# A change to a kernel

A Trainium2 kernel in raw Bass. Each change is traced through the code before it is run; then its result is given, and at the end why.

## The inputs

From the reference program:

~~~python
D_MODEL = 1024
BATCH = 1
SEQ = 256
DEPTH = 2
N_A_LAYERS = DEPTH // 2
N_B_LAYERS = DEPTH - N_A_LAYERS
N_DENSE = (DEPTH + 1) // 2
N_MOE = DEPTH // 2
D_RNN = D_MODEL
RNN_BLOCKS = 8
RNN_BLOCK_W = D_RNN // RNN_BLOCKS
CONV_W = 4
LRU_C = 8.0
HEAD_DIM = 64
N_Q_HEADS = D_MODEL // HEAD_DIM
N_KV_HEADS = 4
GROUP = N_Q_HEADS // N_KV_HEADS
WINDOW = 128
BLOCK = 128
ROPE_THETA = 10000.0
D_FF = 3 * D_MODEL
N_EXPERTS = 8
TOP_K = 2
D_FF_EXPERT = 7 * D_MODEL // 2
EPS = 1e-6
F32 = jnp.float32
kernel_name = "hybrid_rglru_yoco_swa_sink_moe"
~~~

The reference program's inputs, by name, type and shape:

~~~text
x: float32 [1, 256, 1024]
c: float32 [1, 1024]
positions: int32 [1, 256]
ada_w: float32 [2, 1024, 6144]
ada_b: float32 [2, 6144]
mix_norm: float32 [2, 1024]
ffn_norm: float32 [2, 1024]
a_w_in: float32 [1, 1024, 2048]
a_conv_w: float32 [1, 4, 1024]
a_conv_b: float32 [1, 1024]
a_gx_w: float32 [1, 8, 128, 128]
a_gx_b: float32 [1, 1024]
a_ga_w: float32 [1, 8, 128, 128]
a_ga_b: float32 [1, 1024]
a_lambda: float32 [1, 1024]
a_w_out: float32 [1, 1024, 1024]
kv_norm: float32 [1024]
kv_ada_w: float32 [1024, 2048]
kv_ada_b: float32 [2048]
w_kv: float32 [1024, 512]
k_norm: float32 [64]
b_w_q: float32 [1, 1024, 1024]
b_q_norm: float32 [1, 64]
b_sinks: float32 [1, 16]
b_w_o: float32 [1, 1024, 1024]
f_w_gu: float32 [1, 1024, 6144]
f_w_down: float32 [1, 3072, 1024]
m_router: float32 [1, 1024, 8]
m_w_gu: float32 [1, 8, 1024, 7168]
m_w_down: float32 [1, 8, 3584, 1024]
~~~

## The kernel

This version passes the check below. Parts that the changes do not touch are left out, as marked.

~~~python
import math
from contextlib import ExitStack
import concourse.bass as bass
from concourse import mybir
F32 = mybir.dt.float32
I32 = mybir.dt.int32
F32R = mybir.dt.float32r
BF16 = mybir.dt.bfloat16
ALU = mybir.AluOpType
ACT = mybir.ActivationFunctionType
AX = mybir.AxisListType
P = 128
D = 1024
SEQ = 256
KC = D // P
NB = SEQ // P
D_FF = 3 * D
FE = 7 * D // 2
E = 8
HD = 64
NH = D // HD
# ... lines 22 to 24 left out
CAP = 96
NBLK = -(-SEQ // CAP)
# ... lines 27 to 29 left out
UC = 512
PAIRS_DENSE = D_FF // (2 * P)
TB = 32
TBLKS = CAP // TB
SW = FE // 2
SUPERS = FE // SW
ROWS = SW // P
SEG = SW // 4
# ... lines 38 to 43 stand in the diff
SLOT_RANK = (0, 3, 4, 1, 5, 6, 2)
FEW = 3
CAP_FEW = 64
BLOCKS = [TBLKS] + [2 if r < FEW else TBLKS for r in SLOT_RANK]
ROW_PICK = 4
# ... lines 49 to 51 left out
class Signal:
    def __init__(self, sem):
        self.sem, self.n = sem, 0
    def up(self, ins):
        ins.then_inc(self.sem, 1)
        self.n += 1
def build(nc, x, c, positions, inv_freq, ada_w, ada_b, mix_norm, ffn_norm, a_w_in, a_conv_w, a_conv_b,
          a_gx_w, a_gx_b, a_ga_w, a_ga_b, a_lambda, a_w_out, kv_norm, kv_ada_w, kv_ada_b, w_kv,
          k_norm, b_w_q, b_q_norm, b_sinks, b_w_o, f_w_gu, f_w_down, m_router, m_w_gu, m_w_down, out):
    ctx = ExitStack()
    with ctx:
        def sb(name, shape, dt=F32):
            return ctx.enter_context(nc.sbuf_tensor(name, shape, dt))
        def sem(name):
            return ctx.enter_context(nc.semaphore(name))
        ring_all = sb("ring", [P, RING * SLOT])
        ring = [ring_all[:, i * SLOT:(i + 1) * SLOT] for i in range(RING)]
        xT = sb("xT", [P, KC, SEQ])
        A = sb("A", [P, KC, SEQ])
# ... lines 71 to 80 left out
        ones = sb("ones", [P, P])
        mean_w = sb("mean_w", [P, P])
        before = sb("before", [P, P], BF16)
        ones_b = sb("ones_b", [P, P], BF16)
        mask = sb("mask", [P, 3 * P])
        iota = sb("iota", [P, NBLK * CAP])
# ... lines 87 to 99 left out
        sinks = sb("sinks", [P, NH])
        half_pi = sb("half_pi", [P, 1])
        ssq = sb("ssq", [P, 2, 8])
        mx = sb("mx", [P, NH, 2])
        nm = sb("nm", [P, NH, 2])
        sm = sb("sm", [P, NH, 2])
        es = sb("es", [P, NH, 2])
        rt_w = sb("rt_w", [P, KC, E])
        rt = sb("rt", [P, 12, NB, E + 1])
        rts = sb("rts", [P, 8, NB])
# ... lines 110 to 116 left out
        bank = [psum[:, i, :] for i in range(8)]
        with ExitStack() as region:
            def shared(name, shape, dt=F32):
                return region.enter_context(nc.sbuf_tensor(name, shape, dt))
            H = shared("H", [P, KC, SEQ])
            G = shared("G", [P, KC, SEQ])
            B = shared("B", [P, KC, SEQ])
            C = shared("C", [P, KC, SEQ])
            Dd = shared("Dd", [P, KC, SEQ])
            dup = shared("dup", [P, 1024])
            spare = shared("spare", [P, 1024])
            rtmp = shared("rtmp", [P, UC])
            kT = shared("kT", [P, NKV, SEQ])
            vt = shared("vt", [P, NB, NKV * HD])
            sqb = shared("sqb", [P, 2, UC])
            qw = shared("qw", [P, 2, UC])
        with ExitStack() as region:
            dhi = shared("dhi", [P, WB, 1024], F32R)
            fh = shared("fh", [P, KC, SEQ], F32R)
            fl = shared("fl", [P, KC, SEQ], F32R)
            dlo = shared("dlo", [P, WB, 1024], F32R)
            gh = shared("gh", [P, 2, 2, SEQ], F32R)
            gl = shared("gl", [P, 2, 2, SEQ], F32R)
        with ExitStack() as region:
            xe = shared("xe", [P, 2, KC, CAP])
            sg = shared("sg", [P, 3, SEG])
            hs = shared("hs", [P, 3, SEG])
            hT = shared("hT", [P, 2, ROWS, CAP])
            y = shared("y", [P, D])
            acc = shared("acc", [P, NB, D])
            unshared = shared("unshared", [P, 256])
            late_acc = shared("late_acc", [P, 2, UC])
# ... lines 149 to 154 stand in the diff
            turned = shared("turned", [P, SEQ], F32R)
            y_hi = shared("y_hi", [P, D], F32R)
        ada_acc = lambda v: (sqb if v % 4 < 2 else qw)[:, v % 2, :]
        cpad = dup[:, 0:32 * KC].rearrange("p (k m) -> p k m", k=KC)
        cpad_late = spare[:, 768:1024].rearrange("p (k m) -> p k m", k=KC)
        iota_i = rtmp[:, 0:NBLK * CAP].bitcast(I32)
# ... lines 161 to 168 left out
        htok = A[:, :, :].rearrange("p k n -> p (k n)").rearrange("p (b n) -> p b n", b=NB)
# ... lines 170 to 174 left out
        row_ms, row_rms, row_rstd = mx[:, 0, :], mx[:, 1, :], mx[:, 2, :]
        g2row = xT[:, 0:4, :].rearrange("p k n -> p (k n)")
        orow = xT[:, 4:8, :].rearrange("p k n -> p (k n)")
        sel = mask[:, 0:NB * CAP].rearrange("p (b n) -> p b n", b=NB)
        selg = rms[:, 0:NB * CAP].rearrange("p (b n) -> p b n", b=NB)
        selT = rstd[0:CAP, :]
# ... lines 181 to 187 left out
        CB = P
        CB_FFN, CB_KVN, CB_CONVW, CB_CONVB, CB_GXB, CB_GAB, CB_LAM, CB_C = (
            CB, CB + 16, CB + 24, CB + 56, CB + 64, CB + 72, CB + 80, CB + 88)
        NB_ROWS = 96
        par_in = sem("par_in")
# ... lines 193 to 198 stand in the diff
        cols_ready = sem("cols_ready")
        x_tp = sem("x_tp")
        xb_full = sem("xb_full")
        gate_full = sem("gate_full")
        gate_free = sem("gate_free")
# ... lines 204 to 259 left out
        pv_mm = sem("pv_mm")
# ... lines 261 to 268 left out
        rt_a = sem("rt_a")
        rt_d = sem("rt_d")
# ... lines 271 to 273 left out
        ms_ready = sem("ms_ready")
        root_done = sem("root_done")
        rstd_ready = sem("rstd_ready")
        ht_done = sem("ht_done")
# ... lines 278 to 284 stand in the diff
        add_mm = sem("add_mm")
        added = sem("added")
        cpad_ready = sem("cpad_ready")
        late_mm = sem("late_mm")
        late_done = sem("late_done")
        g2_bias_in = sem("g2_bias_in")
        g2_mm = sem("g2_mm")
        g2_done = sem("g2_done")
# ... lines 293 to 295 left out
        y_ready = sem("y_ready")
# ... lines 297 to 305 left out
        unit_used = sem("unit_used")
        silu_ready = sem("silu_ready")
# ... lines 308 to 314 left out
        def moe_part(gu, down, kind, t, c):
            if kind == "d":
                rows_of = down[SW * t:SW * t + SW, :].rearrange("(p i) n -> p (i n)", p=P)
                return rows_of[:, SW * c:SW * c + SW]
            c0 = SW * t + (FE if kind == "u" else 0)
            return gu[c * P:(c + 1) * P, c0:c0 + SW]
        def job_raw(slot):
            return ring_all[:, SW * slot:SW * slot + SW]
        def job_pair(gu, down, kind, t, c, i):
            at = SW * (i % JOB_SLOTS)
            dst = ring_all[:, at:at + 2 * SW]
            if kind == "d":
                rows_of = down[SW * t:SW * t + SW, :].rearrange("(p i) n -> p (i n)", p=P)
                return dst, rows_of[:, SW * c:SW * c + 2 * SW]
            c0 = SW * t + (FE if kind == "u" else 0)
            return (dst.rearrange("p (k n) -> p k n", k=2),
                    gu[c * P:(c + 2) * P, c0:c0 + SW].rearrange("(k p) n -> p k n", p=P))
# ... lines 332 to 425 left out
        for t in range(PAIRS_DENSE):
            unit(("gu", t), gate_up_of(f_w_gu[0], D_FF, t), (dlo_ready, dense_steps.index((t, 3)) + 1))
            if t % 2:
                unit(("down", t // 2), down_of(f_w_down[0], t // 2), (dlo_ready, dense_steps.index((t, 5)) + 1))
# ... lines 430 to 439 left out
        U0 = len(units)
        full_at, sofar = [], [0] * RING
        for u in range(U0):
            s = (u - U0) % RING
# ... lines 444 to 461 stand in the diff
            return [last_use[U0 - RING + s] for s in range(first, last + 1)]
        acc_tasks = 6
        ACC_FREE_AT = {T: T // 2 + 1 for T in range(6)}
        def after(eng, sem, v):
# ... lines 466 to 469 left out
        def more_jobs(eng, job, **how):
# ... lines 471 to 473 left out
            with eng.If(most > CAP):
                with eng.Fori(0, E) as e:
                    n = eng.value_load(cnt_i[0:1, bass.ds(e, 1)], min_val=0, max_val=SEQ)
                    with eng.If(n > CAP):
                        for b in range(1, NBLK):
                            j = eng.snap(reg, min_val=E, max_val=E * NBLK)
                            job(j, e, b, **how)
                            eng.reg_add(reg, reg, 1)
        def dense_raw(t, part):
# ... lines 483 to 490 stand in the diff
        y_banks = psum[:, 6:8, :].rearrange("p b n -> p (b n)")
        listed = rank[:, 2, :, :]
        pieces = [(n, i) for i in range(2) for n in range(NB)]
        picked = lambda e, k: psum[:, 3 + k // 4, (k % 4) * CAP:(k % 4) * CAP + TB * BLOCKS[e]]
# ... lines 495 to 501 left out
        xrow_bank = lambda n, half: bank[((3, 1), (4, 5))[n][half]]
# ... lines 503 to 516 left out
        def _(sp):
            sp.dma_start(xin[:, 0:NB, :], x[0].rearrange("(b p) n -> p b n", p=P)).then_inc(x_in, 16)
            for dst, r, src in rows[:ROWS_ON_SP]:
                v = src.rearrange("(r n) -> r n", n=P)
                sp.dma_start(dst[r:r + v.shape[0], :], v).then_inc(par_in, 16)
            for u, parts in enumerate(units):
                s = full_at[u][0]
                if u >= RING:
                    sp.wait_ge(*last_use[u - RING])
                for dst, src in parts:
                    sp.dma_start(dst(ring[s]), src).then_inc(ring_full[s], 16)
                if u == RING - 1:
                    with nc.allow_non_contiguous_dma(reason="256 positions, one per partition"):
                        sp.dma_start(pos_i[:, :], positions[0].rearrange("(b p) -> p b", p=P)).then_inc(misc_in, 16)
                    sp.dma_start(inv_bc[:, :], inv_freq.to_broadcast([P, HD // 2])).then_inc(misc_in, 16)
                    sp.dma_start(kg[:, :], k_norm[None, :].to_broadcast([P, HD])).then_inc(misc_in, 16)
                    sp.dma_start(qg[:, :], b_q_norm.to_broadcast([P, HD])).then_inc(misc_in, 16)
                    sp.dma_start(sinks[:, :], b_sinks.to_broadcast([P, NH])).then_inc(misc_in, 16)
                    sp.dma_start(rt_w[:, :, :], m_router[0].rearrange("(k p) e -> p k e", p=P)).then_inc(misc_in, 16)
            taken = {FIRST: (m_w_gu[0][FIRST], m_w_down[0][FIRST])}
            def weights_of(e):
                if e not in taken:
                    if e == 1:
                        sp.wait_ge(order_ready, 1)
                    at = sp.value_load(order_i[0:1, e - 1:e], min_val=0, max_val=E - 1)
                    taken[e] = (m_w_gu[0][bass.ds(at, 1)].rearrange("o r n -> (o r) n"),
                                m_w_down[0][bass.ds(at, 1)].rearrange("o r n -> (o r) n"))
                return taken[e]
            for s, (kind, e, t) in enumerate(moe_sets):
                for c in range(PER_SET):
# ... lines 547 to 553 stand in the diff
                sp.dma_start(out[0][n * P:(n + 1) * P, cols_of_i], acc[:, n, cols_of_i]).then_inc(out_set, 16)
            sp.wait_ge(out_set, 16 * len(pieces))
            def job(j, e, blk=0):
                gu = m_w_gu[0][bass.ds(e, 1)].rearrange("o r n -> (o r) n")
                down = m_w_down[0][bass.ds(e, 1)].rearrange("o r n -> (o r) n")
                for s, (kind, _, t) in enumerate(job_sets):
                    for c in range(0, PER_SET, 2):
                        i = PER_SET * s + c
                        sp.wait_ge(unit_used, j * UNITS + (i - JOB_SLOTS + 2))
                        dst, src = job_pair(gu, down, kind, t, c, i)
                        sp.dma_start(dst, src).then_inc(unit_full[i % JOB_SLOTS], 16)
                for n in range(NB):
                    rows_n = out[0][n * P:(n + 1) * P, :]
                    if n:
                        sp.wait_ge(orow_out, j * 32 + (16 * n - 32 * E))
                    sp.dma_start(orow[:, :], rows_n).then_inc(orow_in, 16)
                    sp.wait_ge(orow_done, j * 4 + (2 * n + 2 - 4 * E))
                    sp.dma_start(rows_n, orow[:, :]).then_inc(orow_out, 16)
            sp.wait_ge(cnt_ready, 1)
            more_jobs(sp, job)
        @block.gpsimd
        def _(pool):
            made = Signal(consts)
# ... lines 577 to 581 left out
            do(nc.gpsimd.memset(ones[:, :], 1.0))
            do(nc.gpsimd.memset(mean_w[:, :], 1.0 / D))
            do(nc.gpsimd.memset(cpad[:, :, :], 0.0))
            do(nc.gpsimd.affine_select(out=ident[:, :], in_=ones[:, :], compare_op=ALU.is_equal, fill=0.0, base=0,
                                       pattern=[[-1, P]], channel_multiplier=1))
            do(nc.gpsimd.affine_select(out=sums[:, :], in_=ones[:, :], compare_op=ALU.is_gt, fill=0.0, base=0,
                                       pattern=[[1, P]], channel_multiplier=-1))
            do(nc.gpsimd.tensor_copy(before[:, :], sums[:, :]))
            do(nc.gpsimd.tensor_copy(ones_b[:, :], ones[:, :]))
# ... lines 591 to 595 left out
            do(nc.gpsimd.iota(iota_i[:, :], pattern=[[1, NBLK * CAP]], base=0, channel_multiplier=0))
# ... lines 597 to 601 left out
            for e in range(E):
                for n in range(NB):
                    nc.gpsimd.tensor_scalar(pick[:, n, e, :], iota[:, 0:CAP], listed[:, n, e:e + 1], None,
                                            ALU.is_equal).then_inc(pick_ready, 1)
        @block.scalar
        def _(act):
            step = Signal(act_step)
            def then(ins, signal=None):
                s = signal or step
                s.up(ins)
                act.wait_ge(s.sem, s.n)
# ... lines 613 to 661 left out
            def ada_copy(v):
# ... lines 663 to 665 left out
                nc.scalar.activation(sums[:, :], bank[2 + v % 2][:, 0:P], ACT.Copy).then_inc(ada_rowed, 1)
# ... lines 667 to 708 left out
            def dense_hi(n):
                t, part = dense_steps[n]
                if part == 0 or (part == 4 and t % 2 == 0):
                    slot, at = full_at[name_of[("gu", t) if part == 0 else ("down", t // 2)]]
                    act.wait_ge(ring_full[slot], at)
# ... lines 714 to 717 left out
                nc.scalar.activation(dhi[:, n % WB, :], dense_raw(t, part), ACT.Copy).then_inc(dhi_ready, 1)
# ... lines 719 to 721 left out
            for k in range(KC):
                act.wait_ge(fx_ready, k + 1)
                nc.scalar.activation(fh[:, k, :], A[:, k, :], ACT.Copy).then_inc(fh_ready, 1)
            for n, (t, part) in enumerate(dense_steps):
# ... lines 726 to 731 left out
                if (part == 0 and t) or (m == PAIRS_DENSE - 1 and part == 4):
                    act.wait_ge(dense_used, dense_steps.index((m, 3)) + 1)
# ... lines 734 to 736 left out
                if (part == 1 and t) or (m == PAIRS_DENSE - 1 and part == 4):
                    act.wait_ge(hid_done, m + 1)
                    nc.scalar.activation(gh[:, m % 2, :, :], silu[:, :, :], ACT.Copy).then_inc(gh_ready, 1)
# ... lines 740 to 778 left out
            ex, pt = Signal(exp_done), Signal(pT_evac)
            def exps(p):
                act.wait_ge(nm_done, p + 1)
                for j in range(2):
                    h = 2 * p + j
                    nc.scalar.activation(Pb[p % 3][:, j, 0:P], Pb[p % 3][:, j, 0:P], ACT.Exp, bias=nm[:, h, 0:1],
                                         accum_out=sm[:, h, 0:1])
                    nc.scalar.activation(Pb[p % 3][:, j, P:3 * P], Pb[p % 3][:, j, P:3 * P], ACT.Exp,
                                         bias=nm[:, h, 1:2], accum_out=sm[:, h, 1:2])
                act.wait_ge(es_set, p + 1)
                then(nc.scalar.activation(es[:, 2 * p:2 * p + 2, :], es[:, 2 * p:2 * p + 2, :], ACT.Exp), ex)
            def copy_p(p):
                act.wait_ge(pT_mm, p + 1)
                if p >= 2:
                    act.wait_ge(pv_mm, p - 1)
                then(nc.scalar.activation(PT[:, 2 * (p % 2):2 * (p % 2) + 2, :], psum[:, 4:6, 0:3 * P], ACT.Copy), pt)
            exps(0)
            copy_T(4)
            for p in range(NH // 2):
                if p + 1 < NH // 2:
                    exps(p + 1)
                if p == 1:
                    for at, v in enumerate((27, 26)):
                        act.wait_ge(late_mm, at + 1)
                        nc.scalar.activation(late_acc[:, v - 26, :], late_bank(v)[:, :], ACT.Copy).then_inc(late_done, 1)
# ... lines 804 to 810 left out
            xsq = Signal(xsq_done)
            for half in range(2):
                act.wait_ge(xrow_tp, half + 1)
                for n in range(NB):
                    then(nc.scalar.activation(squared, xrow_bank(n, half)[:, :], ACT.Square,
                                              accum_out=row_sq[:, n, half:half + 1]), xsq)
            act.wait_ge(ms_ready, 1)
            then(nc.scalar.activation(row_rms, row_ms, ACT.Sqrt, scale=1.0 / D, bias=eps[:, 0:1]), Signal(root_done))
            act.wait_ge(rstd_ready, 1)
            ht = Signal(ht_done)
            for half in range(2):
# ... lines 822 to 833 stand in the diff
                    for k in range(4 * i, 4 * i + 4):
                        ins = nc.scalar.activation(xe[:, 0, k, :], bank[6 + i][:, (k % 4) * CAP:(k % 4 + 1) * CAP],
                                                   ACT.Identity, scale=aff[:, 32 + k:33 + k], bias=mod[:, 88 + k:89 + k])
                    ins.then_inc(xe_ready, 1)
            def scale_rows(e):
                act.wait_ge(rows_mm, e)
                for k in range(KC):
                    ins = nc.scalar.activation(xe[:, e % 2, k, 0:TB * BLOCKS[e]], picked(e, k), ACT.Identity,
# ... lines 842 to 850 stand in the diff
                    half = slice(512 * i, 512 * i + 512)
                    act.wait_ge(y_ready, 2 * e + i + 1)
                    nc.scalar.activation(y_hi[0:n, half], y[0:n, half], ACT.Copy).then_inc(y_hi_ready, 1)
            def g2_bias():
                act.dma_start(g2row[:, :], ada_b[1][None, 5 * D:6 * D].to_broadcast([P, D])).then_inc(g2_bias_in, 16)
            def silu_few(q, g_end):
                act.wait_ge(unit_used, g_end)
                after(act, hs_ready, q)
                nc.scalar.activation(sg[:, 0:2, :], gate_banks[:, 0:2, 0:SEG], ACT.Silu).then_inc(silu_ready, 1)
            def silu_of(q, g_end):
                act.wait_ge(unit_used, g_end)
                after(act, hs_ready, q)
                nc.scalar.activation(sg[:, :, :], gate_banks[:, :, 0:SEG], ACT.Silu).then_inc(silu_ready, 1)
            def last_quarter(b, signal):
                return nc.scalar.activation(y[TB * b:TB * b + TB, 768:1024], y_banks[96:128, 256 * b:256 * b + 256],
                                            ACT.Copy).then_inc(signal, 1)
            def y_out(e):
                act.wait_ge(unit_used, used_up_to(moe_sets, "d", e, SUPERS - 1))
                after(act, add_mm, len(pieces) * e)
                if not three[e]:
                    nc.scalar.activation(y[0:CAP_FEW, 512:1024], y_banks[CAP_FEW:P, 0:512], ACT.Copy).then_inc(y_moved, 1)
                    return
# ... lines 873 to 878 stand in the diff
                    continue
                if t == SUPERS - 1 and e:
                    copy_turned(e - 1)
                    if e + 1 < E:
                        scale_rows(e + 1)
                    y_out(e - 1)
                    y_high(e - 1)
                (silu_of if three[e] else silu_few)(SUPERS * e + t, PER_SET * (s + 1))
                if t == SUPERS - 1 and e == 0:
# ... lines 888 to 894 stand in the diff
                    if kind == "g":
                        silu_of(j * SUPERS + t, j * UNITS + PER_SET * (s + 1))
                act.wait_ge(unit_used, j * UNITS + UNITS)
                nc.scalar.activation(y[0:CAP, 0:768], y_banks[0:CAP, 0:768], ACT.Copy).then_inc(y_plain, 1)
# ... lines 899 to 901 left out
                nc.scalar.activation(selT, bank[7][0:CAP, 0:SEQ], ACT.Copy).then_inc(selT_ready, 1)
# ... lines 903 to 905 left out
        def _(dve):
            step = Signal(dve_step)
            v_ = nc.vector
            def then(ins, signal=None):
                s = signal or step
                s.up(ins)
                dve.wait_ge(s.sem, s.n)
            dve.wait_ge(par_tp, 1)
            then(v_.tensor_copy(cols[:, 0:P + NB_ROWS], bank[5][:, 0:P + NB_ROWS]), Signal(cols_ready))
            xs = Signal(x_new)
# ... lines 916 to 919 left out
            ad, mr, rw = Signal(ada_done), Signal(mod_ready), Signal(router_w)
# ... lines 921 to 925 left out
            asum = Signal(ada_sum)
# ... lines 927 to 929 left out
            def ada_chunk(v, k):
                slot, at = full_at[name_of[("ada", v)]]
                w = ring[slot][:, 0:KC * UC].rearrange("p (k n) -> p k n", k=KC)[:, k, :]
                if k == 0:
                    if v >= 4:
                        dve.wait_ge(ada_mm, v - 3)
                    dve.wait_ge(ring_full[slot], at)
# ... lines 937 to 1005 left out
            def conv(k):
                half = side_bank(k // 2)[:, SEQ * (k % 2):SEQ * (k % 2) + SEQ]
# ... lines 1008 to 1191 left out
            def copy_o(p):
                dve.wait_ge(pv_mm, p + 1)
# ... lines 1194 to 1231 left out
            then(v_.tensor_tensor(mskb[:, :].rearrange("p (b e) -> p b e", b=NB), R(2), R(5), ALU.add),
                 Signal(mask_ready))
            then(v_.tensor_tensor(msk, R(2), R(5), ALU.add))
            then(v_.tensor_tensor(col(3), col(1), col(0), ALU.subtract), Signal(rt_d))
# ... lines 1236 to 1238 left out
            def counts_and_gates():
                then(v_.tensor_copy(counts, pos_bank[:, NB * E:NB * E + E]), Signal(counts_read))
                dve.wait_ge(rt_a, 1)
# ... lines 1242 to 1247 left out
            def select(g, e, blk):
                after(dve, xg_mm, g * 2)
                for n in range(NB):
                    ins = v_.tensor_scalar(sel[:, n, :], iota[:, blk * CAP:(blk + 1) * CAP],
# ... lines 1252 to 1254 left out
            def product(q, u_end):
                dve.wait_ge(unit_used, u_end)
                dve.wait_ge(silu_ready, q + 1)
                after(dve, hT_ready, q)
                v_.tensor_tensor(hs[:, :, :], sg[:, :, :], up_banks[:, :, 0:SEG], ALU.mult).then_inc(hs_ready, 1)
            def product_few(q, u_end):
                dve.wait_ge(unit_used, u_end)
                dve.wait_ge(silu_ready, q + 1)
                after(dve, hT_ready, q)
                v_.tensor_tensor(hs[:, 0:2, :], sg[:, 0:2, :], up_banks[:, 0:2, 0:SEG], ALU.mult).then_inc(hs_ready, 1)
            def turn_hidden(t, q):
                dve.wait_ge(hs_ready, q + 1)
                for g in range(4):
                    for j in range(TBLKS):
                        rows_, seg = (j, g) if g < TBLKS else (g, j)
                        ins = v_.transpose(hT[32 * g:32 * g + 32, t % 2, :, TB * j:TB * j + TB],
                                           hs[TB * rows_:TB * rows_ + TB, seg, :].rearrange("p (s i) -> p i s", i=ROWS))
                ins.then_inc(hT_ready, 1)
            def turn_few(t, q):
                dve.wait_ge(hs_ready, q + 1)
                for g in range(4):
                    for j in range(2):
                        r0 = CAP_FEW * (g // 2) + TB * j
                        ins = v_.transpose(hT[32 * g:32 * g + 32, t % 2, :, TB * j:TB * j + TB],
                                           hs[r0:r0 + TB, g % 2, :].rearrange("p (s i) -> p i s", i=ROWS))
                ins.then_inc(hT_ready, 1)
            def g2_out():
                dve.wait_ge(g2_mm, 1)
# ... lines 1283 to 1289 stand in the diff
                then(v_.tensor_scalar(of(1), msk, -float(SEQ), float(SEQ), ALU.mult, ALU.add))
                then(v_.tensor_tensor(of(0), of(1), pos, ALU.add))
            def orders():
                every = lambda ap: ap[:, None, :].to_broadcast([P, SORTED, SORTED])
# ... lines 1294 to 1299 left out
                then(v_.tensor_scalar(key[:, 1:E], place, float(FEW), float(CAP - CAP_FEW), ALU.is_lt, ALU.mult))
# ... lines 1301 to 1303 left out
                then(v_.tensor_reduce(rts[:, 7, 0:1], counts, AX.X, ALU.max))
                then(v_.tensor_copy(cnt_i[:, E:E + 1], rts[:, 7, 0:1]))
                then(v_.tensor_copy(cnt_i[:, 0:E], counts), Signal(cnt_ready))
# ... lines 1307 to 1309 left out
                then(v_.tensor_copy(order_i, place), Signal(order_ready))
# ... lines 1311 to 1316 left out
                then(v_.tensor_copy(listed[:, :, 0], rank[:, 0, :, 0]), Signal(rank_ready))
            def y_scale(e):
                dve.wait_ge(unit_used, used_up_to(moe_sets, "d", e, SUPERS - 1))
                after(dve, add_mm, len(pieces) * e)
                n, c = (CAP, 768) if three[e] else (CAP_FEW, 512)
                v_.tensor_tensor(y[0:n, 0:c], y_banks[0:n, 0:c], g2row[0:n, 0:c], ALU.mult).then_inc(y_ready, 1)
                dve.wait_ge(y_moved, y_moves[e + 1])
                v_.tensor_tensor(y[0:n, c:1024], y[0:n, c:1024], g2row[0:n, c:1024], ALU.mult).then_inc(y_ready, 1)
            def y_low(e):
                n = TB * BLOCKS[e]
                for i in range(2):
                    half = slice(512 * i, 512 * i + 512)
                    dve.wait_ge(y_hi_ready, 2 * e + i + 1)
                    v_.tensor_tensor(y_lo[0:n, half], y[0:n, half], y_hi[0:n, half].bitcast(F32),
# ... lines 1331 to 1337 stand in the diff
                    v_.scalar_tensor_tensor(out=part, in0=bank[3 + p][:, :], scalar=tg[:, n, e:e + 1], in1=part,
                                            op0=ALU.mult, op1=ALU.add).then_inc(added, 1)
            select(0, 0, 0)
            counts_and_gates()
# ... lines 1342 to 1349 stand in the diff
                elif kind == "u":
# ... lines 1351 to 1358 stand in the diff
                    add_rows(e - 1)
            def job(j, e, blk=0):
                select(j + (1 - E), e, blk)
                for b in range(NB):
                    ins = v_.tensor_scalar(selg[:, b, :], iota[:, blk * CAP:(blk + 1) * CAP],
# ... lines 1364 to 1366 left out
                for s, (kind, _, t) in enumerate(job_sets):
                    if kind == "u":
                        product(j * SUPERS + t, j * UNITS + PER_SET * (s + 1))
                        turn_hidden(t, j * SUPERS + t)
                for n in range(NB):
                    dve.wait_ge(orow_in, j * 32 + (16 * (n + 1) - 32 * E))
                    for i in range(2):
                        dve.wait_ge(back_mm, j * 4 + (2 * n + i + 1 - 4 * E))
                        half = slice(512 * i, 512 * i + 512)
                        then_x(v_.tensor_tensor(back, bank[(2, 3, 6, 7)[2 * n + i]][:, :], g2row[:, half], ALU.mult),
                               j * 4 + (2 * n + i + 1 - 4 * E))
                        v_.tensor_tensor(orow[:, half], orow[:, half], back, ALU.add).then_inc(orow_done, 1)
                        dve.wait_ge(orow_done, j * 4 + (2 * n + i + 1 - 4 * E))
                dve.wait_ge(orow_out, j * 32 + (32 - 32 * E))
            def then_x(ins, at):
                ins.then_inc(orow_mul, 1)
                dve.wait_ge(orow_mul, at)
            more_jobs(dve, job)
        @block.tensor
        def _(pe):
            mm = nc.tensor.matmul
            def transposed(dst, src, i=ident):
                return nc.tensor.transpose(dst, src, i)
            half_ones = ones[:, :].bitcast(BF16)[:, None, :].to_broadcast([P, 2, 2 * P])
            def keep_clock(b, times):
                for _ in range(times):
                    mm(b, ident[:, :].bitcast(BF16)[:, 0:P], half_ones, start=True, stop=True)
# ... lines 1394 to 1405 left out
            def arrived(name):
                s, at = full_at[name_of[name]]
                pe.wait_ge(ring_full[s], at)
# ... lines 1409 to 1548 left out
            for n, (t, part) in enumerate(dense_steps):
# ... lines 1550 to 1554 left out
                if part < 4:
                    for a in range(2):
# ... lines 1557 to 1559 left out
                        for c in range(4):
                            half, i = c // 2, c % 2
# ... lines 1562 to 1606 left out
            def scores(p):
                if p:
                    pe.wait_ge(sc_evac, p)
                pe.wait_ge(qkT_done, 4 if p < NH // 4 else 6)
# ... lines 1611 to 1628 left out
            def values(p):
# ... lines 1630 to 1642 left out
                last.then_inc(pv_mm, 1)
# ... lines 1644 to 1702 left out
            values(NH // 2 - 1)
            pe.wait_ge(sc_evac, NH // 2)
# ... lines 1705 to 1709 left out
            for i in range(4):
                pe.wait_ge(x_new, 12 + i + 1)
                for k in (2 * i, 2 * i + 1):
                    for n in range(NB):
                        last = transposed(xrow_bank(n, k // 4)[:, (k % 4) * P:(k % 4 + 1) * P],
# ... lines 1715 to 1718 left out
            for k in range(KC):
                for n in range(NB):
                    last = mm(bank[0][:, n * E:(n + 1) * E], xT[:, k, n * P:(n + 1) * P], rt_aff[:, k, :],
# ... lines 1722 to 1725 left out
            mm(pos_bank[:, 0:E], before[:, :], mskb[:, 0:E], start=True, stop=True)
            mm(pos_bank[:, E:2 * E], before[:, :], mskb[:, E:2 * E], start=True, stop=False)
            mm(pos_bank[:, E:2 * E], ones_b[:, :], mskb[:, 0:E], start=False, stop=True)
            mm(pos_bank[:, 2 * E:3 * E], ones_b[:, :], mskb[:, 0:E], start=True, stop=False)
            mm(pos_bank[:, 2 * E:3 * E], ones_b[:, :], mskb[:, E:2 * E], start=False, stop=True).then_inc(pos_mm, 1)
            keep_clock(bank[2][:, :], 3)
            pe.wait_ge(ht_done, 4)
            def gather(g):
                pe.wait_ge(sel_ready, g + 1)
                for k in range(KC):
                    for n in range(NB):
                        last = mm(bank[6 + k // 4][:, (k % 4) * CAP:(k % 4 + 1) * CAP],
                                  htok[:, n, k * P:(k + 1) * P], sel[:, n, :], start=n == 0, stop=n == NB - 1)
                    if k % 4 == 3:
# ... lines 1740 to 1747 stand in the diff
                pe.wait_ge(pick_ready, NB * E)
                for n in range(NB):
                    last = transposed(bank[5][0:rows_of, n * P:(n + 1) * P], pick[:, n, e, 0:rows_of], ident[:, :])
                last.then_inc(turn_mm, 1)
            def add_rows_of(e):
                rows_of = TB * BLOCKS[e]
                pe.wait_ge(turn_set, e + 1)
# ... lines 1755 to 1760 stand in the diff
                    mm(bank[3 + p][:, :], who, y_hi[0:rows_of, half], start=True, stop=False)
                    mm(bank[3 + p][:, :], who, y_lo[0:rows_of, half], start=False,
                       stop=True).then_inc(add_mm, 1)
            def pick_rows(e):
                pe.wait_ge(pick_ready, NB * (e + 1))
                for k in range(KC):
                    for n in range(NB):
                        last = mm(picked(e, k), htok[:, n, k * P:(k + 1) * P], pick[:, n, e, 0:TB * BLOCKS[e]],
                                  start=n == 0, stop=n == NB - 1)
                last.then_inc(rows_mm, 1)
            def in_step(banks, b, k, w, few=False):
                first, last = k == 0, k == KC - 1
                block = lambda n: xe[:, b, k, TB * n:TB * n + TB]
                for seg in range(2 if few else TBLKS):
                    for g in range(4):
                        if few:
                            n, c0 = g % 2, SEG * (2 * (g // 2) + seg)
                        else:
                            n, c0 = (g, SEG * seg) if g < TBLKS else (seg, SEG * g)
                        ins = mm(banks[TB * g:TB * g + TB, seg, 0:SEG], block(n), w[:, c0:c0 + SEG], start=first,
                                 stop=last, skip_group_check=True)
                return ins
            def y_pieces(few):
                if few:
# ... lines 1785 to 1787 left out
            def down_step(t, i, raw, few=False):
                begins, last = t == 0 and i == 0, t == SUPERS - 1 and i == ROWS - 1
                for g, o0, n, b, c0 in y_pieces(few):
                    q0 = (D * i + c0) // 256
                    whole = n == 256 or q0 // 7 == (q0 + 1) // 7
                    for part in range(1 if whole else 2):
                        size = n if whole else 256
                        at = D * i + c0 + 256 * part
                        ins = mm(y_banks[TB * g:TB * g + TB, o0 + 256 * part:o0 + 256 * part + size],
                                 hT[:, t % 2, i, TB * b:TB * b + TB], raw(at // SW)[:, at % SW:at % SW + size],
                                 start=begins and part == 0 and o0 in (0, 512), stop=last, skip_group_check=True)
# ... lines 1799 to 1812 stand in the diff
                    after(pe, hs_ready, q)
                    if e and t == SUPERS - 1:
# ... lines 1815 to 1830 stand in the diff
                            if q + 1 < SUPERS * E:
# ... lines 1832 to 1837 stand in the diff
                for k in range(KC):
                    arrive(n0 + k)
# ... lines 1840 to 1848 stand in the diff
                def arrive(i):
                    if i % 2 == 0:
                        pe.wait_ge(unit_full[i % JOB_SLOTS], j * per_job + job_full(i % JOB_SLOTS, i))
                gather(j + (1 - E))
                for s, (kind, _, t) in enumerate(job_sets):
                    n0 = PER_SET * s
                    if kind == "g":
                        if t == 0:
                            pe.wait_ge(xe_ready, 2 * j + (4 - 2 * E))
                        pe.wait_ge(silu_ready, j * SUPERS + t)
                    elif kind == "u":
                        pe.wait_ge(hs_ready, j * SUPERS + t)
                    else:
                        pe.wait_ge(hT_ready, j * SUPERS + (t + 1))
                    if kind == "d":
                        for i in range(ROWS):
                            for c in range(-(-4 * i // 7), (4 * i + 3) // 7 + 1):
                                arrive(n0 + c)
                            last = down_step(t, i, lambda c: job_raw((n0 + c) % JOB_SLOTS))
                            if (4 * i + 4) // 7 > 4 * i // 7:
                                last.then_inc(unit_used, 1)
                        continue
                    for k in range(KC):
                        arrive(n0 + k)
                        banks = gate_banks if kind == "g" else up_banks
                        in_step(banks, 0, k, job_raw((n0 + k) % JOB_SLOTS)).then_inc(unit_used, 1)
                pe.wait_ge(y_plain, j * 4 + (4 - 4 * E))
                pe.wait_ge(selg_ready, j + (1 - E))
                for b in range(NB):
                    last = transposed(bank[7][0:CAP, b * P:(b + 1) * P], selg[:, b, :], ident[:, :])
                last.then_inc(selT_mm, 1)
                pe.wait_ge(selT_ready, j + (1 - E))
                for n in range(NB):
                    for i in range(2):
                        mm(bank[(2, 3, 6, 7)[2 * n + i]][:, :], selT[:, n * P:(n + 1) * P],
                           y[0:CAP, 512 * i:512 * i + 512], start=True, stop=True).then_inc(back_mm, 1)
# ... lines 1885 to 1905 left out
~~~

## The check

Each version is built for the chip and then run in the instruction-level simulator with its race detector on. The run must end, and the outputs must be finite and agree with the reference within bounds. A version can fail by a data race, a semaphore race, a deadlock, NaN or inf, wrong values, a read of memory that it has not written, or a refusal by the build. The simulator fills memory that was never written with NaN and refuses most reads of bytes that still belong to an earlier tile.

## Change 1, to the kernel above

~~~diff
--- before.py
+++ after.py
@@ -38,6 +38,7 @@
 PER_SET = 8
 UNITS = 3 * SUPERS * PER_SET
 SLOTS = 18
+ONCE = (13, 14)
 JOB_SLOTS = 16
 FIRST = 0
 SORTED = E - 1
@@ -149,6 +150,9 @@
             ring_more = shared("ring_more", [P, 2 * SW])
             pick = shared("pick", [P, NB, E, CAP])
         with ExitStack() as region:
+            shared("ahead_of_once", [P, 2 * KC * CAP + 6 * SEG + ROWS * CAP])
+            ring_once = shared("ring_once", [P, 2 * SW])
+        with ExitStack() as region:
             shared("ahead_of_y", [P, 2 * KC * CAP + 6 * SEG + 2 * ROWS * CAP])
             y_lo = shared("y_lo", [P, D], F32R)
             shared("ahead_of_turned", [P, NB * D])
@@ -193,6 +197,7 @@
         x_in = sem("x_in")
         misc_in = sem("misc_in")
         ring_full = [sem(f"ring_full{i}") for i in range(RING)]
+        once_full = [sem(f"once_full{i}") for i in range(len(ONCE))]
         unit_full = [sem(f"unit_full{i}") for i in range(SLOTS)]
         consts = sem("consts")
         par_tp = sem("par_tp")
@@ -278,7 +283,7 @@
         rank_ready = sem("rank_ready")
         pick_ready = sem("pick_ready")
         xrow_tp = sem("xrow_tp")
-        xrow_done = sem("xrow_done")
+        rows_begun = sem("rows_begun")
         out_set = sem("out_set")
         turn_mm = sem("turn_mm")
         turn_set = sem("turn_set")
@@ -444,18 +449,25 @@
             sofar[s] += 16 * len(units[u])
             full_at.append((s, sofar[s]))
         assert PER_SET * len(job_sets) == UNITS and UNITS % JOB_SLOTS == 0 and len(moe_sets) == E * len(job_sets)
-        def unit_at(n):
-            return 16 * (n // SLOTS + 1)
+        def turn_of(n):
+            return n if n < ONCE[0] else n - len(ONCE)
+        def unit_full_at(n):
+            if n in ONCE:
+                return once_full[ONCE.index(n)], 16
+            return unit_full[turn_of(n) % SLOTS], 16 * (turn_of(n) // SLOTS + 1)
         three = [b == TBLKS for b in BLOCKS]
         y_moves = [sum(TBLKS if m else 1 for m in three[:e]) for e in range(E + 1)]
         per_job = 16 * UNITS // JOB_SLOTS
         def job_full(slot, i):
-            return 16 * -(-(E * UNITS - slot) // SLOTS) - E * per_job + 16 * (i // JOB_SLOTS + 1)
+            return 16 * -(-(E * UNITS - len(ONCE) - slot) // SLOTS) - E * per_job + 16 * (i // JOB_SLOTS + 1)
         moe_place = [*range(11), 16, 17, *range(11, 16)]
         def slot_free(n):
-            if n >= SLOTS:
-                return [(unit_used, n - SLOTS + 1)]
-            at = moe_place[n]
+            if n in ONCE:
+                return [(pv_mm, NH // 2)]
+            before_it = turn_of(n) - SLOTS
+            if before_it >= 0:
+                return [(unit_used, before_it + 1 + (len(ONCE) if before_it >= ONCE[0] else 0))]
+            at = moe_place[turn_of(n)]
             if at >= 16:
                 return [(pv_mm, NH // 2)]
             first, last = SW * at // SLOT, (SW * at + SW - 1) // SLOT
@@ -483,8 +495,11 @@
             row = part if part < 4 else 2 * (t % 2) + part - 4
             s = full_at[name_of[("gu", t) if part < 4 else ("down", t // 2)]][0]
             return ring[s][:, 1024 * row:1024 * (row + 1)]
-        def moe_raw(slot):
-            at = moe_place[slot]
+        def moe_raw(n):
+            if n in ONCE:
+                at = ONCE.index(n)
+                return ring_once[:, SW * at:SW * at + SW]
+            at = moe_place[turn_of(n) % SLOTS]
             return ring_all[:, SW * at:SW * at + SW] if at < 16 else ring_more[:, SW * (at - 16):SW * (at - 15)]
         late_bank = lambda v: bank[0 if v == 26 else 7]
         gate_banks, up_banks = psum[:, 0:3, :], psum[:, 3:6, :]
@@ -547,7 +562,7 @@
                     n = PER_SET * s + c
                     for free in slot_free(n):
                         sp.wait_ge(*free)
-                    sp.dma_start(moe_raw(n % SLOTS), moe_part(*weights_of(e), kind, t, c)).then_inc(unit_full[n % SLOTS], 16)
+                    sp.dma_start(moe_raw(n), moe_part(*weights_of(e), kind, t, c)).then_inc(unit_full_at(n)[0], 16)
             for p, (n, i) in enumerate(pieces):
                 cols_of_i = slice(512 * i, 512 * i + 512)
                 sp.wait_ge(added, len(pieces) * (E - 1) + p + 1)
@@ -822,12 +837,6 @@
                 for n in range(NB):
                     then(nc.scalar.activation(htok[:, n, 512 * half:512 * half + 512], xrow_bank(n, half)[:, :],
                                               ACT.Identity, scale=row_rstd[:, n:n + 1]), ht)
-            for n in range(NB):
-                for half in (1, 0):
-                    nc.scalar.activation(acc[:, n, 512 * half:512 * half + 512], xrow_bank(n, half)[:, :],
-                                         ACT.Copy).then_inc(xrow_done, 1)
-            act.wait_ge(rt_d, 1)
-            then(nc.scalar.activation(rts[:, 4, :], rts[:, 3, :], ACT.Exp), Signal(rt_a))
             def take(first):
                 for i in range(2):
                     act.wait_ge(xg_mm, first + i)
@@ -842,9 +851,9 @@
                                                scale=aff[:, 32 + k:33 + k], bias=mod[:, 88 + k:89 + k])
                 ins.then_inc(xe_scaled, 1)
             def copy_turned(e):
-                n = TB * BLOCKS[e]
+                n, to = TB * BLOCKS[e], turned if e < E - 1 else selT
                 act.wait_ge(turn_mm, e + 1)
-                nc.scalar.activation(turned[0:n, :], bank[5][0:n, 0:SEQ], ACT.Copy).then_inc(turn_set, 1)
+                nc.scalar.activation(to[0:n, :], bank[5][0:n, 0:SEQ], ACT.Copy).then_inc(turn_set, 1)
             def y_high(e):
                 n = TB * BLOCKS[e]
                 for i in range(2):
@@ -873,6 +882,8 @@
                 for b in range(TBLKS):
                     last_quarter(b, y_moved)
             take(1)
+            act.wait_ge(rt_d, 1)
+            then(nc.scalar.activation(rts[:, 4, :], rts[:, 3, :], ACT.Exp), Signal(rt_a))
             g2_bias()
             for s, (kind, e, t) in enumerate(moe_sets):
                 if kind != "g":
@@ -888,7 +899,6 @@
                     scale_rows(1)
             copy_turned(E - 1)
             y_out(E - 1)
-            y_high(E - 1)
             def job(j, e, blk=0):
                 take(j * 2 + (3 - 2 * E))
                 for s, (kind, _, t) in enumerate(job_sets):
@@ -1283,7 +1293,7 @@
                 dve.wait_ge(g2_bias_in, 16)
                 for i in range(2):
                     half = g2row[:, 512 * i:512 * i + 512]
-                    v_.scalar_tensor_tensor(out=half, in0=bank[6 + i][:, :], scalar=1.0, in1=half,
+                    v_.scalar_tensor_tensor(out=half, in0=bank[i][:, :], scalar=1.0, in1=half,
                                             op0=ALU.add, op1=ALU.add).then_inc(g2_done, 1)
             def ranks():
                 of = lambda i: rank[:, i, :, :]
@@ -1331,7 +1341,10 @@
                                      ALU.subtract).then_inc(y_lo_ready, 1)
             def add_rows(e):
                 if e == 0:
-                    dve.wait_ge(xrow_done, 2 * NB)
+                    for n in range(NB):
+                        v_.tensor_scalar(acc[:, n, :], htok[:, n, :], row_rms[:, n:n + 1], None,
+                                         ALU.mult).then_inc(rows_begun, 1)
+                    dve.wait_ge(rows_begun, NB)
                 for p, (n, i) in enumerate(pieces):
                     dve.wait_ge(add_mm, len(pieces) * e + p + 1)
                     part = acc[:, n, 512 * i:512 * i + 512]
@@ -1342,8 +1355,6 @@
             ranks()
             orders()
             for s, (kind, e, t) in enumerate(moe_sets):
-                if s == 3:
-                    g2_out()
                 if kind == "u" and three[e]:
                     product(SUPERS * e + t, PER_SET * (s + 1))
                     turn_hidden(t, SUPERS * e + t)
@@ -1351,8 +1362,12 @@
                     product_few(SUPERS * e + t, PER_SET * (s + 1))
                     turn_few(t, SUPERS * e + t)
                 elif kind == "d" and t == SUPERS - 1:
+                    if e == 0:
+                        g2_out()
+                        dve.wait_ge(g2_done, 2)
                     y_scale(e)
-                    y_low(e)
+                    if e < E - 1:
+                        y_low(e)
                     if e == E - 1:
                         add_rows(e)
                 elif kind == "g" and t == SUPERS - 1 and e:
@@ -1740,8 +1755,9 @@
                         last.then_inc(xg_mm, 1)
             def g2_rows():
                 pe.wait_ge(late_done, 2)
+                pe.wait_ge(silu_ready, SUPERS + 1)
                 for i in range(2):
-                    last = mm(bank[6 + i][:, :], ones[:, :], late_acc[:, i, :], start=True, stop=True)
+                    last = mm(bank[i][:, :], ones[:, :], late_acc[:, i, :], start=True, stop=True)
                 last.then_inc(g2_mm, 1)
             def turn_pick(e):
                 rows_of = TB * BLOCKS[e]
@@ -1755,6 +1771,12 @@
                 if e + 2 < E:
                     pe.wait_ge(xe_scaled, e + 2)
                 for p, (n, i) in enumerate(pieces):
+                    if e == E - 1:
+                        if n == 0:
+                            pe.wait_ge(y_ready, 2 * e + i + 1)
+                        mm(bank[3 + p][:, :], selT[0:rows_of, n * P:(n + 1) * P],
+                           y[0:rows_of, 512 * i:512 * i + 512], start=True, stop=True).then_inc(add_mm, 1)
+                        continue
                     if n == 0:
                         pe.wait_ge(y_lo_ready, 2 * e + i + 1)
                     who, half = turned[0:rows_of, n * P:(n + 1) * P], slice(512 * i, 512 * i + 512)
@@ -1799,14 +1821,15 @@
                 return ins
             gather(0)
             def arrive(n):
-                pe.wait_ge(unit_full[n % SLOTS], unit_at(n))
+                pe.wait_ge(*unit_full_at(n))
             for s, (kind, e, t) in enumerate(moe_sets):
                 q, n0, few = SUPERS * e + t, PER_SET * s, not three[e]
                 if kind == "g":
                     after(pe, silu_ready, q)
+                    if q == SUPERS + 1:
+                        pe.wait_ge(g2_done, 2)
                     if t == 0 and e == 0:
                         pe.wait_ge(counts_read, 1)
-                        pe.wait_ge(xrow_done, 2 * NB)
                     elif t == 0:
                         pe.wait_ge(xe_scaled, e)
                 elif kind == "u":
@@ -1815,16 +1838,14 @@
                         pe.wait_ge(added, len(pieces) * e)
                 else:
                     pe.wait_ge(hT_ready, q + 1)
-                    if q == 0:
-                        pe.wait_ge(g2_done, 2)
-                    elif t == 0:
+                    if t == 0 and e:
                         pe.wait_ge(y_ready, 2 * e)
                         pe.wait_ge(added, len(pieces) * e)
                 if kind == "d":
                     for i in range(ROWS):
                         for c in range(-(-4 * i // 7), (4 * i + 3) // 7 + 1):
                             arrive(n0 + c)
-                        last = down_step(t, i, lambda c: moe_raw((n0 + c) % SLOTS), few)
+                        last = down_step(t, i, lambda c: moe_raw(n0 + c), few)
                         if (4 * i + 4) // 7 > 4 * i // 7:
                             last.then_inc(unit_used, 1)
                         if i == ROW_PICK and (t or e == 0):
@@ -1832,6 +1853,8 @@
                                 pe.wait_ge(hs_ready, q + 2)
                             if t:
                                 turn_pick(e)
+                            if t and e == 0:
+                                g2_rows()
                             if e + t + 1 < E:
                                 pick_rows(e + t + 1)
                     continue
@@ -1840,9 +1863,7 @@
                     if s == 0 and k % 4 == 0:
                         pe.wait_ge(xe_ready, 1 + k // 4)
                     banks = gate_banks if kind == "g" else up_banks
-                    in_step(banks, e % 2, k, moe_raw((n0 + k) % SLOTS), few).then_inc(unit_used, 1)
-                    if s == 2 and k == 4:
-                        g2_rows()
+                    in_step(banks, e % 2, k, moe_raw(n0 + k), few).then_inc(unit_used, 1)
                     if kind == "g" and t == SUPERS - 1 and e and k == ADD_STEP:
                         add_rows_of(e - 1)
             def job(j, e, blk=0):
~~~

### Trace

1. Hunks in order.
   - `ONCE = (13, 14)` is new.
   - A new region holds `ring_once` behind a spacer.
   - `once_full` adds two semaphores; `rows_begun` replaces `xrow_done`.
   - `turn_of`, `unit_full_at`, `job_full`, `slot_free` and `moe_raw` renumber the weight slots.
   - SP loads through the new names.
   - ACT loses its copies into `acc`; the `rt_d` wait and `Exp` move after `take(1)`.
   - `copy_turned` of the last expert writes `selT`; `y_high(E - 1)` goes.
   - `g2_out` reads banks 0 and 1 instead of 6 and 7 and moves to the last down set of expert 0.
   - `add_rows(0)` fills `acc` from `htok` and `row_rms`; `y_low(E - 1)` goes.
   - PE's `g2_rows` uses banks 0 and 1 with a new wait and place; the last `add_rows_of` multiplies plain `selT` by `y`; waits on `xrow_done` and `g2_done` change.

2. Set order. The list of `moe_sets` is left out. A down step waits `hs_ready, q + 2`, so the up set q+1 precedes down q. This gives g0 u0 g1 u1 d0 g2 u2 d1 g3 u3 d2 and so on, ending d14 d15. Units 13 and 14 are s=1, c=5 and 6: the first up set. `BLOCKS` is [3,2,3,3,2,3,3,2], so expert 7 is few, with 64 rows.

3. Where `ring_once` lies, in fp32 words per partition. The MoE region is xe 0..1536, sg and hs to 4224, hT to 6912, y to 7936, acc to 9984, unshared to 10240, late_acc to 11264. The spacer is 1536+2688+1344 = 5568, and `ring_once` ends at 9152. It covers hT[:,1], y and the first 1216 words of acc, and adds no space beyond the larger region.

4. Do later owners overwrite a live weight? hT[:,1] is first written by the turn for q=1, behind `product(1, 32)` and its unit_used wait of 32, so units 13 and 14 are spent. y is written after d1's units, and acc in `add_rows(0)` at g3. The old ACT write to acc, which would have hit the weights, is removed. PE reads only after `once_full` reaches 16, with one DMA per semaphore, so the full count means the data landed. This closes.

5. Do earlier owners still use those bytes? In the first region H, G, B, C, Dd are 2048 words each, so `ring_once` covers the last 576 words of B, all of C and 960 words of Dd. The DMA waits `(pv_mm, NH // 2)`, so all eight value steps have finished. The aliases for attention results and `squared` (lines 161 to 174), and the destination in `copy_o`, are left out. An output of `copy_o(7)` in C would race. No printed line puts it there; this stays as residual risk.

6. Slot arithmetic. n=12 is turn 12, and n=15 is turn 13. n=19 is turn 17, place 15. n=20 is turn 18, before_it 0, so it waits unit_used 1. n=33 is turn 31, before_it 13, and waits 13+1+2 = 16, meaning unit 15 is used; unit 15 is turn 13, the same slot. n=383 is turn 381, before_it 363, and waits 366: unit 365 is used. `unit_full_at` for turn 381 is slot 3, 16*22. All agree. Place 16 or 17 uses `ring_more`; the others use `ring_all`.

7. Job counts. Slots hold 382 turns; slot 0 gets 22 loads, as `E * UNITS - len(ONCE) - slot` gives. Jobs add 48 per even slot, matching `per_job`. Could job unit 0, waiting only 370, overwrite physical place 0, which now holds unit 380? SP first waits `out_set`, behind `added` 32, behind the last add matmuls, which follow every down step on PE in order. Closed.

8. Removed `xrow_done` on PE. The xrow banks are 3, 1, 4, 5. Their remaining readers are the squares and the four htok copies; `pe.wait_ge(ht_done, 4)` stands before `gather(0)`, so set g0 and set u0 write free banks. The remaining `counts_read` wait still covers the count read.

9. Moved `Exp`. Does ACT block before supplying `rt_a`? `take(1)` needs `xg_mm` 1 and 2, from gather(0), which needs `sel_ready` 1 and `ht_done` 4. DVE issues `select(0, 0, 0)` before `counts_and_gates`, which waits `rt_a` only after signalling `counts_read`. No printed link makes a cycle.

10. New `g2_rows`. It runs in d1 at i=4, after `hs_ready` 3. Its `silu_ready` wait of 3 means the silu of q=2 has read banks 0 to 2. It writes banks 0 and 1. PE meanwhile writes banks 6, 7, 5 (`turn_pick`) and 3, 4 (`pick_rows(2)`), all different. DVE reads banks 0 and 1 in `g2_out`. The next writer, g3 (q=3), waits `g2_done` 2. Closed, with no bank collision.

11. Could these waits form a cycle? DVE reaches d1 after product 2, waits `g2_mm`, then itself for `g2_done`, then y_scale(0). ACT at g3 does `copy_turned(0)`, `scale_rows(2)` (rows_mm 2, issued in d1 right after g2_rows), then `y_out(0)`, giving `y_moved`. PE g3 needs `g2_done`, already supplied. `add_rows_of(0)` needs y_lo, which follows y_high. Every producer comes earlier.

12. Does `late_acc` survive? y_hi sits at 6912+1024+2048+256 = 10240, exactly on late_acc. y_high(0) waits `y_ready` 1, which DVE raises only after `g2_out` waited `g2_mm`. So PE's read finishes first. Turned sits on `unshared`. g2row is filled by DMA after `take(1)`, later than the router's reads of xT; y_scale reads it only after the new `g2_done` wait. The removed d0 wait protected banks 6 and 7 from g2; now only the take reads precede, covered by `xe_ready`.

13. New `acc` source. htok is x times row_rstd, so times row_rms restores x with fp32 rounding. htok must survive for pick_rows(7), so it is live at g3. ACT wrote it before `ht_done`, PE waited that, and DVE waited PE's unit_used. Whether hidden code rewrites mx[:,1] cannot be read. `rows_begun` 2 is waited before acc accumulates in place. The scalar is a legal [P,1] SBUF operand.

14. Last expert. `copy_turned(7)` writes selT[0:64,:], and `turn_set` 8 precedes the matmuls. Pieces are (0,0),(1,0),(0,1),(1,1) into banks 3, 4, 5, 6. The first two need y[:,0:512], which `y_ready` 15 covers as c=512. The third waits 16. Does piece 3 hit bank 6 while y_banks is read? `y_ready` 16 follows `y_moved` and the earlier DVE read. Bank 5 is free after turn_set. Both operands are fp32, K=64, start partition 0: legal.

15. Missing y_hi and y_lo of expert 7: no printed wait uses their 15th or 16th count. Jobs reuse selT after `selT_mm` and y after later job units, both behind the add matmuls on PE; the Trainium skill says matmuls complete in program order. The call of `add_rows_of(E - 1)` is in left-out lines.

16. Weighing. Counts, banks and aliases close in the printed code. The riskiest access is the early DMA into `ring_once`: its later side closes with `product`'s unit_used wait, its earlier side rests on `(pv_mm, NH // 2)` with some aliases unseen. No printed fault remains, so a pass is forecast.

Verdict before the run: it passes the check (chance of passing: 77 in 100).

### Result

The version passed the check.

## Why change 1 passed

A near version failed with a data race:

~~~text
RaceCondition: Single-core race (core 0)
READ(xT) without proper synchronization with prior op WRITE(xT) which is DVE instruction #733, but this READ is only synchronized with DVE instructions through #724.
Prior Instruction I-5473 : DVE TensorScalarPtr wait:S[g2_bias_in]>=16 out=[dt.float32@xT_set:[[2048, 128], [1, 512]]] in=[dt.float32@psum_set:[[4096, 128], [1, 512]], 1, dt.float32@xT_set:[[2048, 128], [1, 512]]] op0=AluOpType.add reverse0=False op1=AluOpType.add reverse1=False apply_transpose=False is_tensor_scalar_addr=False is_scalar_tensor_tensor=True is_tensor_tensor_scan=False negate_second_output=False  update:S[g2_done]++1
[cut]
~~~

From that version to this one:

~~~diff
--- before.py
+++ after.py
@@ -1365,4 +1365,5 @@
                     if e == 0:
                         g2_out()
+                        dve.wait_ge(g2_done, 2)
                     y_scale(e)
                     if e < E - 1:
~~~

The place that broke in a near version is `g2row`, which is `xT[:, 0:4, :]`. `g2_out()` writes both halves on DVE, and `y_scale(0)` then reads it on DVE.

In the kernel before the change `g2_out()` ran at `s == 3`. PE's first down set held `pe.wait_ge(g2_done, 2)`, so the `unit_used` wait in `y_scale(0)` carried that order. The change moves PE's wait to `q == SUPERS + 1`, after the units `y_scale(0)` waits for. The new `dve.wait_ge(g2_done, 2)` restores the order.

The near version lacks only that line. Its message names `WRITE(xT)`, DVE instruction #733, a 512-wide add with `update:S[g2_done]++1`: one of the two `g2_out` writes. The READ was synchronized with DVE only through #724. The reader is not printed; likely it is the first multiply by `g2row` in `y_scale(0)`.

The rule: program order on DVE does not order a read after a write. The message enforces it, and the Trainium skill's VectorE page says DRAIN does not make it safe. Stale bytes on a chip from the near version: not run.

The trace in hindsight. The forecast was right. Step 12 decided it: "y_scale reads it only after the new g2_done wait". It did not say why DVE must wait for its own write, and step 16 ranked `ring_once` as riskiest instead.

Step 10 is false in "the silu of q=2 has read banks 0 to 2": expert 1 has two blocks, so `silu_few` reads `gate_banks[:, 0:2, 0:SEG]`, banks 0 and 1. Those are the two banks `g2_rows` writes, so its closing stands.

Step 5 rested on left-out aliases and the destination in `copy_o`, step 13 on unseen writers of `mx`, step 15 on the unseen call of `add_rows_of(E - 1)`. The pass settles these for the simulator only.

To carry over. When a change moves a write and the cross-engine wait that ordered it, check whether a later read on the same engine still has a semaphore wait behind that write.
